# A change to a kernel

A Trainium2 kernel in Tile. Each change is traced through the code before it is run; then its result is given, and at the end why.

## The inputs

From the reference program:

~~~python
D_MODEL = 1024
BATCH = 1
SEQ = 1024
DEPTH = 1
CTX_LEN = 256
GRID_W = 64
N_MOD = 6
D_FF = 4 * D_MODEL
CHUNK = 64
NORM_EPS = 1e-6
HY_C = D_MODEL // 4
HY_ORDER = 2
HY_SHORT = 3
HY_EMB = 33
HY_FH = 64
HY_DECAY_TARGET = 1e-2
HY_FAST_PCT = 0.3
HY_SLOW_PCT = 1.5
GLA_H = 4
GLA_VW = 3 * D_MODEL // 8
GLA_KW = GLA_VW // 2
GLA_DK = GLA_KW // GLA_H
GLA_DV = GLA_VW // GLA_H
GLA_RANK = 16
GLA_TAU = 16.0
GDN_H = 4
GDN_W = 3 * D_MODEL // 8
GDN_D = GDN_W // GDN_H
GDN_SHORT = 7
D_MIX = HY_C + GLA_VW + GDN_W
HY_IN = 3 * HY_C
GLA_IN = 2 * GLA_KW + 2 * GLA_VW + 2 * GLA_RANK
GDN_IN = 4 * GDN_W + 4 * GDN_H
IN_SIZES = (HY_IN, GLA_IN, GDN_IN)
N_IN = HY_IN + GLA_IN + GDN_IN
kernel_name = 'hybrid_hyena_gla_gdn_prefix_dit'
F32 = jnp.float32
_drawn_inputs = setup_inputs
def setup_inputs(seed: int = 0) -> dict:
    key = jax.random.key(seed)
    ks = iter(jax.random.split(key, 32))
    nrm = lambda shape, std: std * jax.random.normal(next(ks), shape, F32)
    dt = jnp.exp(jax.random.uniform(next(ks), (DEPTH, 2, GDN_H), F32, math.log(1e-3), math.log(1e-1)))
    return {
        'x': nrm((BATCH, SEQ, D_MODEL), 1.0),
        'c': nrm((BATCH, D_MODEL), 1.0),
        'ctx': nrm((BATCH, CTX_LEN, D_MODEL), 1.0),
        'c_ctx': nrm((D_MODEL,), 1.0),
        'norm1_g': 1.0 + nrm((DEPTH, D_MODEL), 0.05),
        'norm2_g': 1.0 + nrm((DEPTH, D_MODEL), 0.05),
        'w_mod': nrm((DEPTH, D_MODEL, N_MOD * D_MODEL), D_MODEL ** -0.5),
        'b_mod': nrm((DEPTH, N_MOD * D_MODEL), 0.02),
        'w_in': nrm((DEPTH, D_MODEL, N_IN), D_MODEL ** -0.5),
        'w_out': nrm((DEPTH, D_MIX, D_MODEL), D_MIX ** -0.5),
        'hy_conv_w': nrm((DEPTH, HY_SHORT, HY_IN), HY_SHORT ** -0.5),
        'hy_conv_b': nrm((DEPTH, HY_IN), 0.02),
        'hy_f_w1': nrm((DEPTH, HY_EMB, HY_FH), HY_EMB ** -0.5),
        'hy_f_b1': nrm((DEPTH, HY_FH), 0.02),
        'hy_f_w2': nrm((DEPTH, HY_FH, HY_FH), HY_FH ** -0.5),
        'hy_f_b2': nrm((DEPTH, HY_FH), 0.02),
        'hy_f_w3': nrm((DEPTH, HY_FH, HY_ORDER * 2 * HY_C), 0.05 * HY_FH ** -0.5),
        'hy_sin_freq': 1.0 + nrm((DEPTH, 2, HY_FH), 0.05),
        'hy_d': nrm((DEPTH, HY_ORDER, HY_C), 1.0),
        'gla_w_a2': nrm((DEPTH, 2, GLA_RANK, GLA_KW), GLA_RANK ** -0.5),
        'gla_b_a': nrm((DEPTH, 2, GLA_KW), 0.02),
        'gla_norm_g': 1.0 + nrm((DEPTH, GLA_DV), 0.05),
        'gdn_conv_w': nrm((DEPTH, GDN_SHORT, 3 * GDN_W), GDN_SHORT ** -0.5),
        'gdn_a_log': jnp.log(jax.random.uniform(next(ks), (DEPTH, 2, GDN_H), F32, 1.0, 16.0)),
        'gdn_dt_bias': dt + jnp.log(-jnp.expm1(-dt)),
        'gdn_norm_g': 1.0 + nrm((DEPTH, GDN_D), 0.05),
        'w_mlp1': nrm((DEPTH, D_MODEL, D_FF), D_MODEL ** -0.5),
        'w_mlp2': nrm((DEPTH, D_FF, D_MODEL), D_FF ** -0.5),
        'final_norm_g': 1.0 + nrm((D_MODEL,), 0.05),
    }
def setup_inputs(seed=0):
    import zlib
    import numpy as np
    out = dict(_drawn_inputs(seed))
    spreads = {}
    factors = {'hy_conv_b': 2.95,
     'hy_sin_freq': 2.868,
     'gla_b_a': 8.0,
     'gla_norm_g': 5.043,
     'gdn_norm_g': 4.804,
     'hy_f_b2': 3.681}
    for name, (base, spread) in spreads.items():
        noise = np.random.default_rng([zlib.crc32(name.encode()), seed]).standard_normal(out[name].shape)
        drawn = base * np.exp(spread * noise) if base else spread * noise
        out[name] = __import__('jax').numpy.asarray(drawn.astype(out[name].dtype))
    for name, factor in factors.items():
        out[name] = (out[name] * factor).astype(out[name].dtype)
    return out
~~~

## The kernel

This version passes the check below. Parts that the changes do not touch are left out, as marked.

~~~python
import math
from contextlib import ExitStack, contextmanager
import numpy as np
import concourse.bass as bass
from concourse import mybir
F32 = mybir.dt.float32
F32R = mybir.dt.float32r
I32 = mybir.dt.int32
AF = mybir.ActivationFunctionType
ALU = mybir.AluOpType
PSUM = bass.MemoryType.PSUM
DRAM = bass.MemoryType.DRAM
ADD, SUB, MUL, MIN, MAX = ALU.add, ALU.subtract, ALU.mult, ALU.min, ALU.max
D = 1024
L = 1024
# ... lines 16 to 18 left out
_VC = {}
# ... lines 20 to 27 left out
PIX = {n: i for i, n in enumerate(PIECES)}
# ... lines 29 to 47 left out
def consts():
# ... lines 49 to 64 left out
    for nm, a in (("fw", fw), ("iv", iv)):
        a = a.reshape(128, 2, 4, 512)[:, :, list(CLASSES)]
# ... lines 67 to 74 left out
    c["gmask"] = np.ascontiguousarray(np.tile(np.concatenate([g[:32, :, :32], g[32:, :, 32:]]), (2, 1, 1))).astype(np.float32)
# ... lines 76 to 93 left out
def layout(x, c, ctx, c_ctx, norm1_g, norm2_g, w_mod, b_mod, w_in, w_out, hy_conv_w, hy_conv_b, hy_f_w1, hy_f_b1, hy_f_w2, hy_f_b2,
# ... lines 95 to 97 left out
    A = {}
    pk = lambda v, k: np.ascontiguousarray(v.reshape(k, 128).T)
    A["xT"] = np.ascontiguousarray(x[0].T.reshape(8, 128, L))
    A["ctxT"] = np.ascontiguousarray(ctx[0].T.reshape(8, 128, CTX).transpose(1, 0, 2))
    A["cc"] = np.ascontiguousarray(np.stack([c[0].reshape(8, 128).T, c_ctx.reshape(8, 128).T], axis=-1))
    A["wmod"] = np.ascontiguousarray(w_mod[0].reshape(8, 128, 3, 2, 1024).transpose(2, 0, 3, 1, 4))
    W = w_in[0].reshape(8, 128, -1)
    win = np.zeros((len(PIECES), 128, 8, 128), f)
    for i, segs in enumerate(piece_cols()):
        for o, s, n in segs:
            win[i, :, :, o:o + n] = W[:, :, s:s + n].transpose(1, 0, 2)
    A["win"] = win.reshape(len(PIECES), 128, 1024)
    blocks = lambda t, n: np.ascontiguousarray(t.reshape(n, 2, 4, 128, 2, 512).transpose(0, 3, 1, 4, 2, 5)).reshape(n, 128, 2, 2, 2048)
    A["wout"] = blocks(w_out[0].reshape(8, 128, 8, 128).transpose(2, 1, 0, 3), 1)
    A["w1"] = blocks(w_mlp1[0].reshape(8, 128, 32, 128).transpose(2, 1, 0, 3), 4)
    A["w2"] = blocks(w_mlp2[0].reshape(4, 8, 128, 8, 128).transpose(0, 3, 2, 1, 4), 4)
    v = np.zeros((128, NV), f)
    def put(n, a, rows=slice(None)):
# ... lines 116 to 125 left out
    for hh in range(2):
        put("glaba", ba[:, :, hh, :].transpose(2, 0, 1).reshape(48, 4), slice(64 * hh, 64 * hh + 48))
# ... lines 128 to 130 left out
    for d in range(2):
        put("alog", gdn_a_log[0, d][:, None], slice(64 + 32 * d, 68 + 32 * d))
        put("dtb", gdn_dt_bias[0, d][:, None], slice(64 + 32 * d, 68 + 32 * d))
    put("fvec", np.stack([hy_f_b1[0], hy_f_b2[0], hy_sin_freq[0, 0], hy_sin_freq[0, 1]], axis=-1), slice(0, 64))
# ... lines 135 to 139 left out
    A["vecs"] = v
    A["fw1"] = np.ascontiguousarray(hy_f_w1[0])
    A["fw2"] = np.ascontiguousarray(hy_f_w2[0])
    A["fw3"] = np.ascontiguousarray(hy_f_w3[0])
# ... lines 144 to 146 left out
    A["wa2"] = wa.reshape(48, 2, 128)
    return A
# ... lines 149 to 164 left out
PSG = 3
# ... lines 166 to 177 left out
class Build:
    def __init__(self, tc, I, out, dbg=None):
        self.tc, self.nc, self.I, self.out, self.dbg = tc, tc.nc, I, out, dbg or {}
    def show(self, name, ap):
        if name in self.dbg:
            o = self.dbg[name]
            assert tuple(o.shape) == tuple(ap.shape), (name, o.shape, ap.shape)
            self.nc.sync.dma_start(o, ap)
    def mm(self, out, lhsT, rhs, start=True, stop=True, more=False):
        return self.nc.tensor.matmul(out, lhsT=lhsT, rhs=rhs, start=start, stop=stop, skip_group_check=more)
    def mm3(self, out, a, b, start, stop, more=False):
        self.mm(out, a[0], b[0], start, False, more)
        self.mm(out, a[0], b[1], False, False, more)
        self.mm(out, a[1], b[0], False, stop, more)
    def eng(self, key, i=0):
        return {"v": self.nc.vector, "p": self.nc.gpsimd, "a": self.nc.scalar}[ENG[key][i]]
    def copy(self, key, i, out, a):
        e = self.eng(key, i)
        (e.copy if ENG[key][i] == "a" else e.tensor_copy)(out, a)
    def twice(self, key, i, out, a):
        if ENG[key][i] == "a":
            self.nc.scalar.mul(out, a, 2.0)
        else:
            self.tt(out, a, a, ADD, self.eng(key, i))
# ... lines 202 to 206 left out
    def tt(self, out, a, b, op, eng=None):
        return (eng or self.nc.vector).tensor_tensor(out, a, b, op)
# ... lines 209 to 211 left out
        return (eng or self.nc.vector).tensor_scalar(out, a, s1, s2, op0=op0, op1=op1)
    def stt(self, out, a, s, b, op0, op1, eng=None):
        return (eng or self.nc.vector).scalar_tensor_tensor(out, a, s, b, op0=op0, op1=op1)
    def act(self, out, a, f, bias=0.0, scale=1.0):
        if not isinstance(bias, float) or bias == 0.0:
            return self.nc.scalar.activation(out, a, f, bias=bias, scale=scale)
        return self.nc.scalar.activation(out, a, f, bias=self.cst(bias)[:a.shape[0], :], scale=scale)
# ... lines 219 to 229 left out
    def vec(self, n, i=None, rows=slice(None)):
        o, w = _VC[n]
        return self.vecs[rows, o:o + w] if i is None else self.vecs[rows, o + i:o + i + 1]
    def transpose(self, out, in_):
        p0, p1 = in_.base_partition(), in_.base_partition() + in_.shape[0]
        self.nc.tensor.transpose(out, in_, self.ident[p0:p1, p0:p1])
    def split(self, hi, lo, src, he=None, le=None):
        if he is None:
            self.nc.scalar.copy(hi, src)
# ... lines 239 to 244 left out
    def load_w(self, src):
        nc = self.nc
        st = self.W.tile([128, 1024], F32, name="ws", bufs=self.ws)
# ... lines 248 to 252 left out
    def run(self):
        tc, nc = self.tc, self.nc
        self._cst, self.y, self.nT, self.nS, self.rooms = {}, [], 0, 0, {i: i - 9 for i in range(4)}
        with ExitStack() as es:
# ... lines 257 to 262 left out
            self.ones = self.cp.tile([128, 128], F32, name="ones")
            nc.gpsimd.memset(self.ones, 1.0)
            self.A1 = self.cp.tile([128, 8], F32, name="A1")
            self.A1c = self.cp.tile([128, 8], F32, name="A1c")
            self.A2 = self.cp.tile([128, 8], F32, name="A2")
            self.dram()
            def tp(name, bufs, right=False, **k):
                p = tc.tile_pool(reuse_waits="tile", name=name, bufs=bufs, side="right" if right else "left", **k)
# ... lines 271 to 277 stand in the diff
            self.psb, self.pss, self.psd = psb[1], pss[1], psd[1]
            p0 = tp("p0", 1, True)
            self.p0 = p0[1]
            self.filter_load()
            self.mod_start()
            self.norm_load()
            nc.sync.dma_start(self.fw3, self.I["fw3"])
# ... lines 285 to 288 left out
            for _ in self.mod_group(0, self.psb, "psb", self.W, ("wl", "wh")):
# ... lines 290 to 299 left out
            for n_ in SEQ[0].split():
                piece(n_)
                for _ in range(MODN):
                    next(mods, None)
            for _ in mods:
                pass
            close(mw, h, psm, pss, lv)
# ... lines 307 to 316 left out
            self.inverse_start(ia[1])
            dw = tp("dw", 1, True)
            dec = self.gla_decays(dw[1])
            rest = [dec[int(n)] if n.isdigit() else (lambda n=n: (self.gate_piece if n[1] == "g" else piece)(n)) for n in SEQ[2].split()]
            self.rounds([self.inverse([X[2 * i + j]["NT"] for j in range(2)], (ia, ib)[i][1], psi[1], f"psi{i}") for i in range(2)], rest, EVERY)
            close(psi, dw, ib, ia)
            close(psb, cv, w, act)
# ... lines 324 to 333 stand in the diff
            close(g, lv, pss)
            hp, w, nl, psl, pss = tp("hp", 1), tp("W2", 1), tp("nl", 1, True), ps("psl", 4, True), ps("psg", PSG, True)
            self.pss = pss[1]
            self.HP, self.W, self.N, self.psl = hp[1], w[1], nl[1], psl[1]
            gates = self.load_gates([self.HP.tile([128, L], F32, name=f"h{i}") for i in range(GF, GF + 3)], "dg")
            self.load_y(range(5))
            self.gates = gates
            self.y += gates
            self.gdn_loops(X)
            close(nl, n, pss, psl)
# ... lines 344 to 370 left out
    def mod_group(self, g, psum, pname, wpool, wnames):
        nc = self.nc
        ps = psum.tile([128, 512], F32, name=pname)
        for kt in range(8):
            for hf in range(2):
                w = wpool.tile([128, 1024], F32, name=wnames[hf])
                nc.sync.dma_start(w, self.I["wmod"][g, kt, hf])
                for q2 in range(2):
                    q = 2 * hf + q2
                    self.mm(ps[32 * q:32 * q + 32, :], self.cs32[:, kt, :], w[:, 512 * q2:512 * q2 + 512], kt == 0, kt == 7)
            yield
        ms = wpool.tile([128, 1024], F32, name=wnames[0])[:, :512]
        nc.scalar.copy(ms, ps)
# ... lines 384 to 387 left out
        o, _ = _VC["bmod"]
# ... lines 389 to 392 left out
    def mod_rest(self, psum, pool):
        for g in (1, 2):
            yield from self.mod_group(g, psum, "psd", pool, ("mw", "mw"))
        self.stt(self.A2, self.modT[:, 32:40, 0], 1.0, self.vec("n2"), ADD, MUL)
# ... lines 397 to 407 left out
    def filter_features(self):
# ... lines 409 to 415 left out
        def layer(w, src, bi, fi):
            h = P.tile([64, 1024], F32, name="fh", bufs=2)
            for hf in range(2):
                ps = self.psd.tile([128, 512], F32, name="psd")[:64, :]
                self.mm(ps, w, src[:, 512 * hf:512 * hf + 512])
                a = P.tile([128, 512], F32, name="hd", bufs=2)[:64, :]
                k = P.tile([128, 512], F32, name="hd", bufs=2)[:64, :]
                self.ts(a, ps, self.vec("fvec", bi, slice(0, 64)), ADD, self.vec("fvec", fi, slice(0, 64)), MUL)
# ... lines 424 to 432 left out
    def filters(self):
# ... lines 434 to 437 left out
        for i, op in enumerate((ADD, SUB)):
            self.tt(w3[:, :, i, :], v3[:, :, 0, :], v3[:, :, 1, :], op)
        T = {}
        for ri, r in enumerate(CLASSES):
            fw = []
            for i, k in enumerate("hl"):
# ... lines 444 to 448 left out
            for o in range(2):
                S = []
                for mt in range(2):
                    ps = self.pss.tile([128, 512], F32, name="pss")
                    self.mm(ps, hv[:, r, 128 * mt:128 * mt + 128], w3[:, o].rearrange("p d c -> p (d c)"))
                    hd = P.tile([128, 2, 256], F32, name="hd", bufs=2)
                    self.tt(hd, ps.rearrange("p (a b) -> p a b", a=2), dec[:, mt:mt + 1, :].broadcast_to([128, 2, 256]), MUL)
                    if r == 0 and mt == 0:
                        ps = self.pss.tile([128, 512], F32, name="pss")[0:1, 0:256]
                        self.mm(ps, hv[:, 0, 0:1], v3[:, o, 0, :])
                        for i in range(2):
                            self.tt(hd[0:1, i, :], ps, dec[0:1, 0, :], MUL)
                    S.append([P.tile([128, 2, 256], F32R, name="S" + k, bufs=2) for k in "hl"])
                    self.split(S[mt][0], S[mt][1], hd, le=self.eng("Sl", 4 * ri + 2 * o + mt))
                def spectrum(cs, sd):
                    ps = self.pss.tile([128, 512], F32, name="pss")
                    for kt in range(2):
                        for mt in range(2):
                            self.mm3(ps[:, 256 * kt:256 * kt + 256], (fw[0][:, kt, mt, cs, :], fw[1][:, kt, mt, cs, :]), (S[mt][0][:, sd, :], S[mt][1][:, sd, :]),
# ... lines 468 to 470 left out
                for cs, sd in ((0, 0), (1, 1)) if r % 2 == 0 else ((0, 0), (1, 1), (1, 0), (0, 1)):
                    ps = spectrum(cs, sd)
                    if r < 2:
                        T[o, r, cs, sd] = new()
                        nc.scalar.copy(T[o, r, cs, sd], ps)
# ... lines 476 to 481 left out
        for o in range(2):
            t = lambda *k: T[(o,) + k]
            for g, k, a, b, op in ((0, 0, t(0, 0, 0), t(1, 0, 0), ADD), (0, 1, t(0, 1, 1), t(1, 1, 1), ADD),
                                   (2, 0, t(2, 0, 0), t(1, 1, 0), SUB), (2, 1, t(2, 1, 1), t(1, 0, 1), ADD)):
                f = P.tile([128, 512], F32, name=("hd", "ft")[k], bufs=2)
                u = 8 * o + 4 * (g > 0) + 2 * k
                self.tt(f, a, b, op, self.eng("ft", u))
                self.tt(a, a, b, SUB if op == ADD else ADD, self.eng("ft", u + 1))
# ... lines 490 to 496 stand in the diff
        self.x = [tile("alo7"), tile("alo6")] + [self.lvt()[:, :L] for _ in range(4)]
        self.x += [self.CH.tile([128, L], F32, name="ch") for _ in range(2)]
        for k in range(8):
            (nc.scalar if k % 2 else nc.sync).dma_start(self.x[k], self.I["xT"][k])
        self.cx = [t[:, :L].rearrange("p (a b) -> p a b", b=CTX) for t in self.room]
        for i in range(2):
            nc.scalar.dma_start(self.cx[i], self.I["ctxT"][:, 4 * i:4 * i + 4, :])
    def norm_stats(self):
# ... lines 505 to 509 left out
        for a, b in ((0, 512), (512, 1024), (1024, 1280)):
            ps = self.pss.tile([128, 512], F32, name="pss")[:, :b - a]
            for k in range(8):
# ... lines 513 to 516 left out
                self.mm(ps, self.ones, sq, k == 0, k == 7)
# ... lines 518 to 520 left out
            if b == L:
                for k, x in enumerate(self.x):
                    self.tt(x, x, rl, MUL, self.eng("xr", k))
        for x in self.cx:
            self.tt(x, x, rc.unsqueeze(1).broadcast_to([128, 4, CTX]), MUL)
    def norm_apply(self):
        self.stt(self.A1, self.modT[:, 8:16, 0], 1.0, self.vec("n1"), ADD, MUL)
        self.stt(self.A1c, self.modT[:, 8:16, 1], 1.0, self.vec("n1"), ADD, MUL)
        self.hh, self.hl, self.chh, self.chl = [], [], [], []
        for k in range(8):
            self.ts(self.x[k], self.x[k], self.A1[:, k:k + 1], MUL, self.modT[:, k, 0:1], ADD)
            self.parts(self.x[k], self.act_pool, f"ahi{k}", f"alo{k}", 1, self.hh, self.hl, ENG["pl"][k] == "p")
# ... lines 533 to 537 left out
    def parts(self, x, pool, hname, lname, bufs, his, los, pool_lo):
        sh = list(x.shape)
# ... lines 540 to 542 left out
    def proj(self, n, ctx=False):
        w = self.load_w(self.I["win"][PIX[n]])
        res = []
        for a, b in ((0, 512), (512, 1024)) + (((1024, 1280),) if ctx else ()):
            ps = self.psb.tile([128, 512], F32, name="psb")[:, :b - a]
            for k in range(8):
                if a < L:
                    r = (self.hh[k][:, a:b], self.hl[k][:, a:b])
                else:
                    r = (self.chh[k // 4][:, k % 4, :], self.chl[k // 4][:, k % 4, :])
                ks = slice(128 * k, 128 * k + 128)
# ... lines 554 to 560 left out
    def taps(self, res, taps, wname, i, bias):
# ... lines 562 to 564 left out
        for a, b, ps in res:
            self.act(acc[:, a:b], ps, AF.Identity, bias=bias if bias is not None else 0.0, scale=w(hw))
        for a, b, ps in res:
            av, zv = [x.rearrange("p (r c) -> p r c", c=64 if a < L else CTX) for x in (acc[:, a:b], ps)]
            n = av.shape[2]
# ... lines 570 to 596 left out
    def gla_piece(self, n):
# ... lines 598 to 601 left out
        with self.sooner(URGENT):
            for a, b, ps in res:
                if ctx:
                    nc.scalar.copy(t[:, a:b], ps)
                else:
                    nc.scalar.mul(t[:, a:b], ps, 48 ** -0.5)
# ... lines 608 to 614 left out
    def to_tokens(self, acc, nt):
        for t0 in range(0, nt, 4):
# ... lines 617 to 620 left out
            self.nc.scalar.copy(acc[:, 128 * t0:128 * (t0 + m)], ps)
    def gla_start(self, p, G):
        load = lambda n, sh, src: (lambda t: (self.nc.sync.dma_start(t, src), t)[1])(G.tile(sh, F32, name=n, bufs=2 if n == "qT" else 1))
        if p == 0:
            self.gmask = load("gmask", [128, 7, 32], self.I["gmask"])
        return dict(kT=load("kT", [128, LC], self.dz[f"gk{p}"]), qT=load("qT", [128, L], self.dz[f"gq{p}"]))
    def gla_decays(self, P):
# ... lines 628 to 636 left out
        def one(p, d):
            if not x:
                start()
            g, t = [self.CV.tile([128, LC], F32, name="acc", bufs=2) for _ in range(2)]
            ba = self.vec("glaba", 2 * d + p)
            for a, b in ((0, 512), (512, 1024), (1024, 1280)):
                ps = self.psb.tile([128, 512], F32, name="psb")[:, :b - a]
                self.mm(ps, wa2[32 * d:32 * d + 16, p, :], x["ab"][32 * d:32 * d + 16, a:b])
# ... lines 645 to 653 left out
    def gla_pair(self, p, mid, G):
        nc = self.nc
        x = self.gla_start(p, G)
        kT, qT = x["kT"], x["qT"]
        both = G.tile([128, 2 * LC], F32, name="cum")
        cum = [both[:, :LC], both[:, LC:]]
        for d in range(2):
            nc.sync.dma_start(cum[d], self.dcum[p][d])
        c64 = lambda t: t.rearrange("p (a b) -> p a b", b=64)
        bf, rb = cum
        tot = (c64(bf)[:, :, 63:64], c64(rb)[:, :, 0:1])
        yield
        AA = G.tile([128, 2, 2, 8, 32], F32, name="A")
# ... lines 667 to 683 stand in the diff
                    self.tt(v(ek)[:, :, 1, :], rm.broadcast_to([128, nb, s]), v(rb)[:, :, 1, :], SUB, self.eng("ekr", 7 * p + li))
                    self.act(ek[:, :L], ek[:, :L], AF.Exp, scale=1.0 / 16)
# ... lines 686 to 704 stand in the diff
        nc.sync.dma_start(vt, self.dvt[:, :, 192 * p:192 * p + 192])
        S = [G.tile([128, 16, 96], F32, name=f"S{d}") for d in range(2)]
        kts = []
        for d in range(2):
            self.act(dec[:, d, :], tot[d][:, :, 0], AF.Exp, scale=1.0 / 16)
            e = self.lvt()
            self.tt(c64(e), tot[d].broadcast_to([128, 20, 64]), c64(cum[d]), SUB, self.eng("te", 2 * p + d))
            self.act(e, e, AF.Exp, scale=1.0 / 16)
            self.tt(e, e, kT, MUL, self.eng("ke", 2 * p + d))
            kt = self.lvt([128, 10, 128])
            kts.append(kt)
            for t0, nt in ((0, 4), (4, 4), (8, 2)):
                pt = self.pss.tile([128, 512], F32, name="pss")
                for u in range(nt):
                    self.transpose(pt[:, 128 * u:128 * u + 128], e[:, 128 * (t0 + u):128 * (t0 + u) + 128])
                self.copy("kt", 2 * p + d, kt[:, t0:t0 + nt, :], pt[:, :128 * nt].rearrange("p (a b) -> p a b", b=128))
        order = [[16, 17, 18, 19] + list(range(15)), [19, 18, 17, 16] + list(range(15, 0, -1))]
        cur = [None, None]
        for s0 in (0, 10):
            for d in range(2):
                ch = order[d][s0:s0 + 10]
                ps = [self.pss.tile([128, 512], F32, name="pss") for _ in range(2)]
                for i, n in enumerate(ch):
                    r = slice(64 * (n % 2), 64 * (n % 2) + 64)
                    for hh in range(2):
                        self.mm(ps[n % 2][64 * hh:64 * hh + 64, 96 * (i // 2):96 * (i // 2) + 96], kts[d][r, n // 2, 64 * hh:64 * hh + 64],
                                vt[r, n // 2, 96 * hh:96 * hh + 96])
                for i, n in enumerate(ch):
                    if n == 19 and d == 0:
                        o = S[0][:, 0, :]
                    elif n == 16 and d == 1:
                        o = S[1][:, 15, :]
                    elif n < 16:
                        o = S[d][:, n + 1 if d == 0 else n - 1, :]
                    else:
                        o = G.tile([128, 96], F32, name="sc", bufs=2)
                    u = ps[n % 2][:, 96 * (i // 2):96 * (i // 2) + 96]
                    if cur[d] is None:
                        nc.vector.tensor_copy(o, u)
                    else:
# ... lines 745 to 752 stand in the diff
                for off in range(2):
                    c = 32 * (1 - b if off else b)
# ... lines 755 to 775 stand in the diff
            self.act(sq[:, :768], og[:, t:t + 4, :].rearrange("p t e -> p (t e)"), AF.Square)
            nc.vector.tensor_reduce(ss[:, 2 * t:2 * t + 8], sq[:, :768].rearrange("p (t e) -> p t e", e=96), axis=mybir.AxisListType.X, op=ADD)
        self.act(ss, ss, AF.Sqrt, bias=EPS, scale=1.0 / 96)
        nc.vector.reciprocal(ss, ss)
        ov = og.rearrange("p t (h e) -> p (t h) e", h=2)
        self.tt(ov, ov, ss.unsqueeze(2).broadcast_to([128, 16, 96]), MUL, self.eng("ov", p))
        if p == 0:
            self.copy("mid", 0, mid, og[:, :, 128:])
        else:
            m = AA.rearrange("p o h t i -> p (o h t i)").rearrange("p (t e) -> p t e", t=8)
            self.copy("mid", 1, m[:, :, :64], mid)
            self.copy("mid", 2, m[:, :, 64:], og[:, :, :64])
        for i, src in ((0, og[:, :, :128]),) if p == 0 else ((1, m), (2, og[:, :, 64:])):
            gate = self.lvt()[:, :L]
            nc.sync.dma_start(gate, self.dz[f"gg{i}"])
            for hf in range(2):
                ps = self.pss.tile([128, 512], F32, name="pss")
                for u in range(4):
                    self.transpose(ps[:, 128 * u:128 * u + 128], src[:, 4 * hf + u, :])
                c = slice(512 * hf, 512 * hf + 512)
                self.stt(gate[:, c], ps, self.vec("glagn", i), gate[:, c], MUL, MUL)
            nc.sync.dma_start(self.dy[2 + i], gate)
    def gdn_rows(self, room):
        nc = self.nc
        hv = slice(64, 128)
# ... lines 801 to 820 left out
        for d, r in ((0, slice(64, 96)), (1, slice(96, 128))):
            last = c128(g)[r, :, 127:128] if d == 0 else c128(g)[r, :, 0:1]
            self.tt(c128(gl)[r], last.broadcast_to([32, 10, 128]), c128(g)[r], SUB)
        col = {}
        for i, (nm, src, off) in enumerate((("G", g, 0), ("GL", gl, 0), ("LB", sg, 4))):
            c = col[nm] = cols[:, 80 * i:80 * i + 80].rearrange("p (t d h) -> p t d h", t=10, d=2)
            for t0, nt in ((0, 8), (8, 2)):
# ... lines 828 to 830 left out
                for d in range(2):
                    nc.vector.tensor_copy(c[:, t0:t0 + nt, d, :], ps[:, :64 * nt].rearrange("p (t e) -> p t e", e=64)[:, :, 32 * d + off:32 * d + off + 4])
# ... lines 833 to 845 left out
    def gdn_start(self, P):
# ... lines 847 to 854 left out
        for i, n in enumerate(("nG", "kg", "sEG", "sNEG")):
            E[n] = E["cols"][:, i]
        return X
    def gdn_prep(self, hd, NT):
        nc, A, E = self.nc, self.TM, self.E
        bank = lambda: self.psp.tile([128, 512], F32, name="psp")
        hc = slice(96 * hd, 96 * hd + 96)
        k, q = A.tile([128, 10, 96], F32, name="k"), A.tile([128, 8, 96], F32, name="q")
        for n, t in (("k", k), ("q", q)):
            nc.scalar.dma_start(t, self.dtok[n][:, :, hc])
        ss, r = [A.tile([128, 18], F32, name=n) for n in ("ss", "rs")]
# ... lines 866 to 871 left out
        for t, o, nt, eng in ((k, 0, 10, self.eng("pk", hd)), (q, 10, 8, self.eng("pq", hd))):
            self.tt(t, t, r[:, o:o + nt].unsqueeze(2).broadcast_to([128, nt, 96]), MUL, eng)
        for d in range(2):
            kd = A.tile([128, 10, 96], F32, name="kd", bufs=2)
            self.tt(kd, k, E["kg"][:, :, d, hd:hd + 1].broadcast_to([128, 10, 96]), MUL, self.eng("kd", 2 * hd + d))
            nc.sync.dma_start(self.dkn[d][:, :, hc], kd)
        AT = []
        for d in range(2):
            dm = A.tile([128, 8, 128], F32, name="dm", bufs=3)
            db = NT[d]
            row = self.drow[32 * d + hd:32 * d + hd + 1, :]
            nc.scalar.dma_start(dm.rearrange("p t i -> p (t i)"), row[:, :L].broadcast_to([128, L]))
            nc.scalar.dma_start(db[:, 8:].rearrange("p t i -> p (t i)"), row[:, L:].broadcast_to([128, CTX]))
# ... lines 885 to 887 left out
            for x, t0, m in ((db[:, 8:], 8, 2), (dm, 0, 8)):
                self.tt(x, x, E["tri"][:, d:d + 1, :].broadcast_to([128, m, 128]), ADD, self.eng("tri", 4 * hd + 2 * d + (m == 8)))
# ... lines 890 to 892 left out
        for ta in range(0, 10, 2):
# ... lines 894 to 899 left out
            KQ = A.tile([96, 512], F32, name="KQ", bufs=2)[:, :2 * w]
            self.copy("KQ", 5 * hd + ta // 2, KQ, ps[:96, :2 * w])
            nc.sync.dma_start(self.dKQ[hd][:, 256 * ta:256 * ta + 2 * w], KQ)
            ps = bank()
            for tt in range(2):
                c = w * tt
                self.mm(ps[:, w * tt:w * tt + w], KQ[:, c:c + 128], KQ[:, c:c + w])
# ... lines 907 to 914 left out
    def inverse_start(self, P):
        nc, E = self.nc, self.E
        for n, shape, src, dt, eng in (("sel", [128, 16, 128], self.I["sel"], F32R, nc.gpsimd), ("eye", [128, 2, 16], self.I["eye16"], F32, nc.scalar)):
            E[n] = P.tile(shape, dt, name=n)
            eng.dma_start(E[n], src)
    def rounds(self, gens, fill=(), every=1):
        n, fill = 0, list(fill)
# ... lines 922 to 939 left out
        self.on = self.N.tile([128, 8, 384], F32, name="on")
# ... lines 941 to 957 left out
    def head_gate(self, o, tiles, P, gates, gn):
# ... lines 959 to 968 left out
        for i in range(2):
            ov = o[:, i, :].rearrange("p (h e) -> p h e", h=4)
            self.tt(ov, ov, ss[:, i, :].unsqueeze(2).broadcast_to([128, 4, 96]), MUL)
        yield
        a, b = tiles
        for i in range(3):
            ps = self.pss.tile([128, 512], F32, name="pss")[:, :256]
# ... lines 976 to 980 left out
    def gdn_head(self, hd, step, NT, ecol):
        nc, N, E = self.nc, self.N, self.E
        hc = slice(96 * hd, 96 * hd + 96)
        on = self.on[:, :, 96 * hd:96 * hd + 96]
        bank = lambda: self.psl.tile([128, 512], F32, name="psl")
        S = None
        for st in range(10):
# ... lines 988 to 994 left out
            if not first:
# ... lines 996 to 1002 left out
                for d in range(2):
                    for j in range(1 if ctx else 2):
                        self.mm(ps[:, 192 * d + 96 * j:192 * d + 96 * j + 96], kq[:, d, 128 * j:128 * j + 128], S[:, d, :])
# ... lines 1006 to 1015 left out
            for d in range(2):
                self.mm(ps[:, 96 * d:96 * d + 96], NT[d][:, ts[d], :], r[d])
# ... lines 1018 to 1020 left out
            self.copy("u", hd, vn, pv)
            yield
            if st < 9:
                S2 = N.tile([96, 2, 96], F32, name=f"S{hd}", bufs=2)
                if not first:
                    for d in range(2):
                        self.times("S2", 2 * hd + d, S2[:, d, :], S[:, d, :], ecol[:96, d, ts[d]:ts[d] + 1])
                pn = bank()
                for d in range(2):
                    self.mm(pn[:96, 96 * d:96 * d + 96], kv[:, 1, d, hc], vn[:, d, :])
# ... lines 1031 to 1036 left out
                S = S2
            yield
            if not ctx:
                pa = bank()
                for d in range(2):
                    self.mm(pa[:, 96 * d:96 * d + 96], at[:, d, :], vn[:, d, :])
# ... lines 1043 to 1051 left out
    def inverse(self, NTs, A, psi, pname):
        g = int(pname[-1])
        yield from self.inverse_(NTs, A, psi, pname, g)
    def inverse_(self, NTs, A, psi, pname, g):
# ... lines 1056 to 1058 left out
        tile = lambda nm, a, n=npb: A.tile([128, n, a], F32, name=nm)
        quad = q0, q1, q2, q3 = [slice(32 * i, 32 * i + 32) for i in range(4)]
        lo, hi = slice(0, 64), slice(64, 128)
        m0, m1 = self.vec("m0"), self.vec("m1")
        halves = ((0, slice(0, nf), 1), (1, slice(nf, npb), -1))
        bank = lambda n, e: psi.tile([128, 512], F32, name=pname)[:, :n * e].rearrange("p (n e) -> p n e", e=e)
        hs = lambda h: slice(nh * h, nh * h + nh)
        C = tile("i0", 32)
        for d, ds, _ in halves:
            for h in range(2):
                for qi, qd in enumerate(quad):
                    o, i = C[qd, ds, :][:, hs(h), :], NTs[h][d][qd, :, 32 * qi:32 * qi + 32]
                    self.copy("C", 8 * g + 4 * h + qi, o, i)
        off = tile("i1", 32, nf)
        self.ts(off[:, :, 16:32], C[:, :nf, 16:32], m0, MUL, eng=self.eng("off", 2 * g))
        self.ts(off[:, :, 0:16], C[:, nf:, 0:16], m1, MUL, eng=self.eng("off", 2 * g + 1))
        work = A.tile([128, 2, 2, 16, nf], F32, name="i2")
        Lc, Y = work[:, 0], work[:, 1]
        for d, ds, st in halves:
# ... lines 1078 to 1080 left out
        Lp = A.tile([128, 2, 2, 16, nf], F32R, name="i3")
        Lh, Ll = Lp[:, 0], Lp[:, 1]
        self.split(Lh, Ll, Lc)
        for d in range(2):
            self.copy("Y", 2 * g + d, Y[:, d], E["eye"][:, d, :].unsqueeze(2).broadcast_to([128, 16, nf]))
        for j in range(15):
# ... lines 1087 to 1091 left out
            for d in range(2):
                ps = pq[:, d] if both else psi.tile([128, 512], F32, name=pname)[:, :nf * m].rearrange("p (e n) -> p e n", e=m)
                s = E["sel"][:, j if d == 0 else 15 - j, :]
                self.mm(ps, s, Lh[:, d, j + 1:, :], d == 0 or not both, False)
                self.mm(ps, s, Ll[:, d, j + 1:, :], False, d == 1 or not both)
                if not both:
                    self.tt(t[:, d], ps, Y[:, d, j:j + 1, :].broadcast_to([128, m, nf]), MUL)
            yield
            if both:
                self.tt(t, pq, Y[:, :, j:j + 1, :].broadcast_to([128, 2, m, nf]), MUL)
# ... lines 1102 to 1112 left out
        self.copy("T32", 2 * g, T32[:, :nf, 0:16], mix[0][:, :, 0:16])
        self.copy("T32", 2 * g + 1, T32[:, nf:, 16:32], mix[0][:, :, 16:32])
        V = tile("i0", 32, nf)
        for a, w in ((0, 10), (10, 10)):
            ps = bank(w, 32)
            for n in range(w):
                for qd in quad:
                    self.mm(ps[qd, n, :], off[qd, a + n, :], Y16[qd, a + n, :])
            yield
            self.copy("V", 2 * g + a // 10, V[:, a:a + w, :], ps)
            yield
        for a, w in ((0, 10), (10, 10)):
            ps = bank(w, 32)
            for n in range(w):
                for qd in quad:
                    self.mm(ps[qd, n, :], V[qd, a + n, :], mix[1][qd, a + n, :])
            yield
            c = slice(a, a + w)
# ... lines 1131 to 1135 left out
        for h in range(2):
# ... lines 1137 to 1141 left out
            for t in range(nh):
                self.mm(ps[q1, t, :], F_[q0, t, 32:64], Y32[q0, of + t, :])
                self.mm(ps[q3, t, :], F_[q2, t, 96:128], Y32[q2, of + t, :])
                self.mm(ps[q0, t, :], B_[q1, t, 0:32], Y32[q1, ob + t, :])
                self.mm(ps[q2, t, :], B_[q3, t, 64:96], Y32[q3, ob + t, :])
            yield
            self.copy("V64", 2 * g + h, V64, ps)
            yield
            pu = bank(nh, 32)
            for t in range(nh):
                f, b = of + t, ob + t
                self.mm(pu[q0, t, :], V64[q1, t, :], T32[q1, f, :])
                self.mm(pu[q2, t, :], V64[q3, t, :], T32[q3, f, :])
                self.mm(pu[q1, t, :], V64[q0, t, :], T32[q0, b, :])
                self.mm(pu[q3, t, :], V64[q2, t, :], T32[q2, b, :])
            yield
            nc.vector.transpose(Yh[q1, :, 0:32], pu[q0])
            nc.vector.transpose(Yh[q2, :, 32:64], pu[q3])
            for n, (o, i) in enumerate(((F_[q0, :, 32:64], pu[q0]), (F_[q2, :, 96:128], pu[q2]), (B_[q1, :, 0:32], pu[q1]), (B_[q3, :, 64:96], pu[q3]))):
                self.copy("pu", 8 * g + 4 * h + n, o, i)
            for d, o in ((0, of), (1, ob)):
                for qi, qd in enumerate(quad):
                    self.copy("NT", 16 * g + 8 * h + 4 * d + qi, NTs[h][d][qd, :, 32 * qi:32 * qi + 32], T32[qd, o:o + nh, :])
            for qi, qd in enumerate(quad):
                o = of if qi < 2 else ob
                self.copy("Yh", 8 * g + 4 * h + qi, Yh[qd, :, 32 * (qi % 2):32 * (qi % 2) + 32], Y32[qd, o:o + nh, :])
            yield
        for h in range(2):
# ... lines 1170 to 1172 left out
            for a, m in ((0, 8), (8, 2)):
                ps = bank(m, 64)
                for n in range(m):
                    self.mm(ps[hi, n, :], F_[lo, a + n, 64:128], Yh[lo, a + n, :])
                    self.mm(ps[lo, n, :], B_[hi, a + n, 0:64], Yh[hi, a + n, :])
                yield
                self.copy("V128", 4 * g + 2 * h + (a > 0), V[:, a:a + m, :], ps)
                yield
            for a, m in ((0, 8), (8, 2)):
                ps = bank(m, 64)
                for n in range(m):
                    self.mm(ps[lo, n, :], V[hi, a + n, :], F_[hi, a + n, 64:128])
                    self.mm(ps[hi, n, :], V[lo, a + n, :], B_[lo, a + n, 0:64])
                yield
                nc.scalar.copy(F_[lo, a:a + m, 64:128], ps[lo])
                nc.vector.tensor_copy(B_[hi, a:a + m, 0:64], ps[hi])
    def load_y(self, which):
        for i in which:
            self.y.append(self.HP.tile([128, L], F32, name=f"h{i + 3 if i >= GF else i}"))
        for c in range(2):
            for i in which:
                if i < 4 or c == 0:
                    s = slice(512 * c, 512 * c + 512) if i < 4 else slice(0, L)
                    YQ(self.nc).dma_start(self.y[i][:, s], self.dy[i][:, s])
    def hyena(self):
# ... lines 1198 to 1202 left out
        for i in range(4):
            t = self.lvt()
# ... lines 1205 to 1209 left out
    def long_conv(self, o, y, B):
        nc, H = self.nc, self.H
        flat = lambda t: t.rearrange("p a b -> p (a b)")
        bank = lambda: self.pss.tile([128, 512], F32, name="pss")
# ... lines 1214 to 1227 left out
        for kt in range(2):
            for half in range(2):
                fw = table("fw", kt, half).rearrange("p j s (m c k) -> p j s m c k", m=2, c=2)
                for j in range(2):
# ... lines 1232 to 1237 left out
                    nc.scalar.copy(flat(B[kt][CLASSES[i]]), ps)
        for kt in range(2):
            W = self.spectra(o, kt, B[kt])
            for half in range(2):
                iv = table("iv", kt, half).rearrange("p j s (c m) -> p j s c m", c=2)
                for j in range(2):
# ... lines 1244 to 1247 left out
                    for ct in range(2):
                        cc = slice(128 * ct, 128 * ct + 128)
# ... lines 1250 to 1259 left out
        for ct in range(2):
            for hf in range(2):
                g = flat(B[0][2 * ct + hf])
                cols = slice(512 * hf, 512 * hf + 512)
                nc.sync.dma_start(g, self.dz[f"hy{2 + 2 * o + ct}"][:, cols])
                self.tt(y[ct][:, cols], y[ct][:, cols], g, MUL, self.eng("yg", 4 * o + 2 * ct + hf))
    def spectra(self, o, kt, b):
# ... lines 1267 to 1280 left out
        for g, (z, t) in enumerate(((b[3], b[5]), (b[0], b[1]), (b[6], b[2]), (b[4], b[5]))):
            both = lambda k: f[:, g, k:k + 1, :].broadcast_to([128, 2, 256])
# ... lines 1283 to 1304 left out
    def weights(self, src, order):
        gp = self.nc.gpsimd
        at, todo, tiles = {}, [list(t) for t in PLANS[order]], {}
# ... lines 1308 to 1328 left out
        def get(i, p):
            return self.operand(self.W, "S", 4, tiles[at[i]][:, 512 * p:512 * p + 512], gp)
        return get, begin, lambda i: further(at[i])
    def stage(self, src, order, moving, take, after=None, last=None, first=None):
# ... lines 1333 to 1350 left out
        for n, i in enumerate(order):
            begin_w(n + 2)
            if last and n == 6:
                s = [w(i, p) for p in range(4)]
                for j in range(2):
                    c = slice(256 * j, 256 * j + 256)
                    for p in range(4):
                        ps, _ = bank(i, p)
                        for k in range(4):
                            ks = slice(128 * k, 128 * k + 128)
# ... lines 1361 to 1422 left out
        def add(ps, m, c, s=slice(0, 512)):
# ... lines 1424 to 1437 left out
        def take(i, p, ps, s=slice(0, 512)):
# ... lines 1439 to 1462 left out
        ps = self.psb.tile([128, 512], F32, name="psb")
# ... lines 1464 to 1468 left out
        ps = self.psb.tile([128, 512], F32, name="psb")
# ... lines 1470 to 1554 left out
~~~

## The check

Each version is built for the chip and then run in the instruction-level simulator with its race detector on. The run must end, and the outputs must be finite and agree with the reference within bounds. A version can fail by a data race, a semaphore race, a deadlock, NaN or inf, wrong values, a read of memory that it has not written, or a refusal by the build. The simulator fills memory that was never written with NaN and refuses most reads of bytes that still belong to an earlier tile. Tile gives a tile its slot at its first write; tiles of one tag take their slots in the order in which the code first writes them, while other ready work may be reordered; a deadlock over slots is found when the kernel is built. The race detector takes semaphore waits and drains, with what follows from them, as order. Queue order serves between TensorE's matmuls and transposes, except in the row-tile case below; on another engine it does not order a compute instruction's write after an earlier compute instruction's read, whatever the distance. It also counts as data races, when nothing orders them, two engines on one PSUM bank and 32-partition quadrant, reads included; two matmuls from different row tiles of one tiling mode into one bank and quadrant; and two Pool instructions in which different Q7 cores both read or both write the same 16 partitions, the cores being counted from each operand's start partition. A wait on an engine's compute instruction covers its earlier compute instructions. Most reads of SBUF or PSUM bytes last written under another tensor's name are refused, padding included.

## Change 1, to the kernel above

~~~diff
--- before.py
+++ after.py
@@ -271,7 +271,7 @@
                 return p, p.__enter__()
             close = lambda *ps: [p[0].__exit__(None, None, None) for p in ps]
             ps = lambda name, bufs, right=False: tp(name, bufs, right, space=PSUM)
-            self.ws = 1
+            self.ws, self.lvs = 1, 4
             act, w, cv, ch, lv = tp("act", 1), tp("W", 2), tp("cv", 1), tp("ch", 2), tp("lv", 4, True)
             self.act_pool, self.W, self.CV, self.CH, self.LV = act[1], w[1], cv[1], ch[1], lv[1]
             psb, psd, pss, psm = ps("psb", 3), ps("psd", 1), ps("pss", 3, True), ps("psm", 1, True)
@@ -324,10 +324,10 @@
             lv, g, pss = tp("lv2", 4), tp("gla", 1), ps("pss2", 4)
             self.LV, self.pss = lv[1], pss[1]
             mid = g[1].tile([128, 8, 64], F32, name="mid")
-            self.bd = [g[1].tile([128, 16, 2, 64], F32, name=f"bd{i}") for i in range(2)]
-            for t in self.bd:
-                for hh in range(2):
-                    nc.gpsimd.memset(t[64 * hh:64 * hh + 64, :, 1 - hh, :], 0.0)
+            self.lvs = 6
+            self.bd = g[1].tile([128, 16, 2, 64], F32, name="bd")
+            for hh in range(2):
+                nc.gpsimd.memset(self.bd[64 * hh:64 * hh + 64, :, 1 - hh, :], 0.0)
             pairs = [self.gla_pair(p, mid, g[1]) for p in range(2)]
             for p in PAIRS:
                 next(pairs[p], None)
@@ -490,7 +490,7 @@
                 nc.sync.dma_start(self.dF[o][:, :, g, k, :], f.rearrange("p (a b) -> p a b", a=2))
                 nc.sync.dma_start(self.dF[o][:, :, g + 1, k, :], a.rearrange("p (a b) -> p a b", a=2))
     def lvt(self, shape=(128, LC), dt=F32):
-        return self.LV.tile(list(shape), dt, name="lv", bufs=4)
+        return self.LV.tile(list(shape), dt, name="lv", bufs=self.lvs)
     def norm_load(self):
         nc = self.nc
         tile = lambda n: self.act_pool.tile([128, L], F32, name=n)
@@ -667,17 +667,15 @@
         A = [AA[:, i] for i in range(2)]
         halves = [slice(64 * hh, 64 * hh + 64) for hh in range(2)]
         for li, s in enumerate((32, 16, 8, 4, 2, 1, 0)):
-            bd = self.bd[li % 2]
+            eq = self.lvt()
             if s:
-                eq = self.lvt()
                 v = lambda t: t[:, :L].rearrange("p (a h s) -> p a h s", h=2, s=s)
                 nb = L // (2 * s)
                 fm, rm = v(bf)[:, :, 0, s - 1:s], v(rb)[:, :, 1, 0:1]
                 self.tt(v(eq)[:, :, 0, :], v(rb)[:, :, 0, :], rm.broadcast_to([128, nb, s]), SUB, self.eng("eqf", 7 * p + li))
                 self.tt(v(eq)[:, :, 1, :], v(bf)[:, :, 1, :], fm.broadcast_to([128, nb, s]), SUB, self.eng("eqr", 7 * p + li))
                 self.act(eq[:, :L], eq[:, :L], AF.Exp, scale=1.0 / 16)
-                for hh, r in enumerate(halves):
-                    self.tt(bd[r, :, hh, :], c64(eq)[r, :16, :], c64(qT)[r, :, :], MUL, self.eng(f"qh{hh}", 7 * p + li))
+                self.tt(eq[:, :L], eq[:, :L], qT, MUL, self.eng("qh0", 7 * p + li))
                 if s > 1:
                     ek = self.lvt()
                     self.tt(v(ek)[:, :, 0, :], fm.broadcast_to([128, nb, s]), v(bf)[:, :, 0, :], SUB, self.eng("ekf", 7 * p + li))
@@ -686,19 +684,20 @@
                     self.tt(ek[:, :L], ek[:, :L], kT[:, :L], MUL, self.eng("kk", 7 * p + li))
                 keys = ek if s > 1 else kT
             else:
-                for hh, r in enumerate(halves):
-                    self.twice(f"qd{hh}", p, bd[r, :, hh, :], c64(qT)[r, :, :])
-            ps = self.pss.tile([128, 512], F32, name="pss").rearrange("p (h t i) -> p h t i", h=2, i=32)
+                nc.scalar.mul(eq[:, :L], qT, 2.0)
+            ps = [self.pss.tile([128, 512], F32, name="pss")[:, :256].rearrange("p (t i) -> p t i", i=32) for _ in range(2)]
             for n in range(16):
                 for b in range(2):
-                    c = 32 * (b if li else 1 - b)
+                    c = 64 * n + 32 * (b if li else 1 - b)
                     r = 64 * (n % 2) + 32 * b
-                    self.mm(ps[r:r + 32, :, n // 2, :], keys[:, 64 * n + 32 * b:64 * n + 32 * b + 32], bd[:, n, :, c:c + 32])
-            if li < 2:
-                self.copy("A", 2 * p + li, A[li], ps)
-            else:
-                m = self.gmask[:, li:li + 1, :].bitcast(I32).broadcast_to([128, 16, 32])
-                nc.vector.copy_predicated(A[1].rearrange("p h t i -> p (h t) i"), m, ps.rearrange("p h t i -> p (h t) i"))
+                    for hh, hr in enumerate(halves):
+                        self.mm(ps[hh][r:r + 32, n // 2, :], keys[hr, 64 * n + 32 * b:64 * n + 32 * b + 32], eq[hr, c:c + 32])
+            for hh in range(2):
+                if li < 2:
+                    self.copy("A", 2 * p + li, A[li][:, hh], ps[hh])
+                else:
+                    m = self.gmask[:, li:li + 1, :].bitcast(I32).broadcast_to([128, 8, 32])
+                    nc.vector.copy_predicated(A[1][:, hh], m, ps[hh])
         yield
         dec = G.tile([128, 2, 20], F32, name="dec")
         vt = G.tile([128, 10, 192], F32, name="vt")
@@ -745,8 +744,8 @@
                         self.stt(o, cur[d], dec[:, d, n:n + 1], u, MUL, ADD)
                     cur[d] = o
         yield
-        ps = [self.pss.tile([128, 512], F32, name="pss")[:, :384].rearrange("p (t e) -> p t e", e=192) for _ in range(4)]
-        A2 = self.bd[0].rearrange("p (t h) c i -> p t h c i", h=2)
+        ps = [self.pss.tile([128, 512], F32, name="pss")[:, :384].rearrange("p (t e) -> p t e", e=96) for _ in range(4)]
+        A2 = self.bd.rearrange("p (t h) c i -> p t h c i", h=2)
         for par in range(2):
             for b in range(2):
                 r = slice(64 * par + 32 * b, 64 * par + 32 * b + 32)
@@ -755,21 +754,19 @@
                     self.copy("A2", 8 * p + 4 * par + 2 * b + off, A2[r, :, :, par, c:c + 32], A[1 - off][r].rearrange("p h t i -> p t h i"))
         for t in range(8):
             for hh in range(2):
-                self.mm(ps[t // 2][:, t % 2, 96 * hh:96 * hh + 96], A2[:, t, hh].rearrange("p c i -> p (c i)"), vt[:, t, 96 * hh:96 * hh + 96],
-                        hh == 0 and t % 2 == 0, False)
+                self.mm(ps[2 * hh + t // 4][:, t % 4, :], A2[:, t, hh].rearrange("p c i -> p (c i)"), vt[:, t, 96 * hh:96 * hh + 96], t % 4 == 0, False)
         for d in range(2):
-            e, q2 = self.lvt(), self.bd[1 - d]
+            e = self.lvt()
             self.act(e[:, :L], cum[d][:, :L], AF.Exp, scale=1.0 / 16)
-            for hh, r in enumerate(halves):
-                self.tt(q2[r, :, hh, :], c64(e)[r, :16, :], c64(qT)[r, :, :], MUL, self.eng("q2", 4 * p + 2 * d + hh))
+            self.tt(e[:, :L], e[:, :L], qT, MUL, self.eng("q2", 4 * p + 2 * d))
             for t in range(8):
-                for hh in range(2):
+                for hh, hr in enumerate(halves):
                     for par, r in enumerate(halves):
                         n = 2 * t + par
-                        self.mm(ps[t // 2][r, t % 2, 96 * hh:96 * hh + 96], q2[:, n, hh, :], S[d][:, n, :], False, d == 1 and hh == 1 and t % 2 == 1)
+                        self.mm(ps[2 * hh + t // 4][r, t % 4, :], e[hr, 64 * n:64 * n + 64], S[d][hr, n, :], False, d == 1 and t % 4 == 3)
         og = vt[:, :8]
         for i in range(4):
-            self.copy("og", 4 * p + i, og[:, 2 * i:2 * i + 2, :], ps[i])
+            self.copy("og", 4 * p + i, og[:, 4 * (i % 2):4 * (i % 2) + 4, 96 * (i // 2):96 * (i // 2) + 96], ps[i])
         sq = self.lvt()
         ss = G.tile([128, 16], F32, name="ss")
         for t in range(0, 8, 4):
~~~

### Trace

**Step 1. The hunks.**
- H1: adds `self.lvs = 4` for pool `lv`.
- H2: `self.lvs = 6` for pool `lv2`. Tiles `bd0` and `bd1` become one tile `bd`. The Pool memset of `[64*hh:64*hh+64, :, 1-hh, :]` stays.
- H3: `lvt` takes `bufs=self.lvs`, tag `lv`.
- H4: `eq` is taken at every level and multiplied by `qT` in place; `bd` leaves the level loop.
- H5: level 6 fills `eq` with `nc.scalar.mul`. Two `pss` tiles per level, shape [128, 8, 32]. Matmuls contract over 64 partitions `hr`. Evacuation is per `hh`, and `copy_predicated` loses its `rearrange`.
- H6: the four output `ps` tiles are viewed [128, 4, 96]; `A2` views `bd`.
- H7: new bank index `2*hh + t//4`, new start and stop flags, `e` replaces `q2`, new `og` slices.

**Step 2. `lv` slots and space.** One slot is 1280 × 4 = 5120 B. Two more slots add 10240 B; the dropped `bd` tile frees 16 × 2 × 64 × 4 = 8192 B. Net growth is 2048 B per partition, and the total cannot be formed from the printed lines. A level holds `eq` and, for `s > 1`, `ek`, which `keys` names. At `s == 1`, `keys = kT`; at `s == 0`, `keys` still names `kT`. Both `kts` tiles are released by the state matmuls before the yield. Six slots cover this. `lv2` is a fresh pool, so each pool sees one `bufs` value for the tag.

**Step 3. Is `eq` written before it is read?** For `s > 0` the two `tt` lines write halves `h=0` and `h=1` of `eq[:, :L]`. For `s == 0`, `nc.scalar.mul(eq[:, :L], qT, 2.0)` writes all 1024 columns, SBUF to SBUF, legal on ScalarE. The highest read is n=15, `c = 960 + 32 = 992`, columns 992..1023. In `self.tt(eq[:, :L], eq[:, :L], qT, MUL, ...)` both inputs start at partition 0.

**Step 4. Level matmul values.** The old matmul contracted 128 partitions against a block-diagonal `bd`, so head `hh` came only from partitions `64*hh..64*hh+63`. The new one contracts `keys[hr, ...]` with `eq[hr, c:c+32]` directly. For li=0, n=0, b=0: c=32, r=0, t=0. For li=3, n=7, b=1: c=480, r=96, t=3. For li=6, n=15, b=1: c=992, r=96, t=7. The column equals the old `bd[:, n, :, c]` position `64n + c`. All 4 quadrants × 8 values of t are written, each by one `start=True, stop=True` matmul.

**Step 5. Row tiles in the level loop.** Do row tiles 0 and 64 share a bank? The Trainium skill, "PSUM — Partial Sum Buffer", states that writes from different row tiles of one tiling mode into one bank and quadrant collide. Here `ps[hh]` takes only `hr = halves[hh]`, and the two tiles are live together, so they are distinct banks. Slot reuse: `pss2` has 4 slots, two per level, and a reused slot waits on the evacuating copy, which waits on the last matmul. Closed by `ps[hh]`.

**Step 6. Evacuation engines.** `self.copy("A", 2*p + li, ...)` uses the same key as before, so the engine is one that read PSUM already. Each bank has a single reader.

**Step 7. `copy_predicated` operands.** The passing line flattened `A[1]` to `p (h t) i` and read a whole 512-column bank with a mask broadcast to [128, 16, 32]. There the output and source were contiguous and the mask had a zero step, so the three operands already differed in stride. The new operands are `A[1][:, hh]`, [128, 8, 32], contiguous 256 elements at offset 512 + 256·hh of `AA`; mask [128, 8, 32]; source [128, 8, 32] in PSUM. Shapes agree, the stride pattern is the same kind, only one tensor input is in PSUM, and both SBUF operands start at partition 0. `A[1][:, hh]` is first written at li=1.

**Step 8. `bd` as `A2`.** View `[p, t, h, c, i]`; the memset zeroes `c = 1-hh` on partitions `64*hh..`. The copies write `A2[r, :, :, par, c:c+32]` on partitions `64*par..`, that is `c == par`. Zeros and data together cover the tile. The old `q2 = self.bd[0]` overwrite is gone. Pair 1's copies follow pair 0's matmul reads as a write after read on one tile, which Tile tracks.

**Step 9. Output flags.** Bank `2*hh + t//4`, column block `t % 4`, 384 columns. At t=0 `start` is set for banks 0 and 2, at t=4 for banks 1 and 3, over 128 partitions. The blocks t%4 = 1..3 find clear bits and overwrite, the idiom that the same skill page gives for groups in disjoint columns. The `e` matmuls then add on set bits. `stop` fires at d=1, t=3 and t=7, once per `par`, on partition halves 0..63 and 64..127; the old flag also fired once per `par`. No matmul enters that half of that bank afterwards.

**Step 10. Output values.** The old contraction of `q2[:, n, hh, :]` with `S[d][:, n, :]` kept only partitions `hr`. The state matmuls wrote head `hh` to partitions `64*hh..`, so `S[d][hr, n, :]` is the right head. Both operands start at the same partition. For t=7, par=1: n=15, columns 960..1023 of `e`.

**Step 11. Row tiles in the output banks.** Bank 2 receives the `A2` matmuls (K=128, M=128, rows from 0) and then `e[64:128, ...]` matmuls (K=64, M=64, rows from 64). Is that two row tiles in one bank? The check counts the case only within one tiling mode; 128×128 and 64×64 are different modes. Within the 64×64 mode, banks 0 and 1 see only row tile 0, banks 2 and 3 only row tile 64. The check also says queue order serves between TensorE's matmuls and transposes "except in the row-tile case below". The lines do not show whether that reaches a full-array matmul followed by a 64-row tile, and the Trainium skill does not say what a mode change orders; "TensorE: Matmul & The Clock Gate" states that matmuls start and end in program order.

**Step 12. `og` copies.** i=0: t 0..3, head 0; i=1: t 4..7, head 0; i=2: t 0..3, head 1; i=3: t 4..7, head 1. This equals `i = 2*hh + t//4`. `og` aliases `vt[:, :8]`, read by the `A2` matmuls; each copy waits on later TensorE matmuls of its bank, which covers them. All 192 columns of 8 blocks are rewritten. The four `ps` tiles fill the 4 slots, as in the passing code, with no yield before the copies.

**Step 13. Slot deadlock.** Two `pss` tiles per level are released by copies that need those matmuls. No `pss` or `lv` tile is held across a yield, so none of them is held over the interleaving through `PAIRS`, whose value is left out.

**Step 14. Forecast.** No certain fault follows from the steps. The riskiest new access is `e[hr, ...]` at row tile 64 adding onto banks 2 and 3 after full-array matmuls; the index `ps[2 * hh + t // 4]` keeps each 64-row tile in its own banks. Next is the 2048 B of growth against an unknown margin. The version is expected to pass.

Verdict before the run: it passes the check (chance of passing: 66 in 100).

### Result

The version passed the check. It also gave the right result on a Trainium2 chip.

## Why change 1 passed

A near version failed with a data race:

~~~text
PsumBankConflict: PSUM bank conflict (core 0): PE WRITE(pss_6307) and the earlier PE WRITE(pss_6307) both use PSUM bank 0, partitions 0-31, and nothing orders them: the earlier instruction is PE instruction #3656 and engine PE is only synchronized with PE instructions through #3654. PSUM collision: two Tensor Engine matmuls from different row tiles (stationary operands at SBUF partitions 0 and 64, tiling mode 64x32) write the same PSUM bank quadrant (partitions 0-31 and 0-31) without ordering. The PE array runs different row tiles of one tiling mode concurrently; on trn2 this is NRT error 1004 (PSUM_COLLISION) at 4 or more fp32 columns per matmul and silently wrong sums at 1-2 columns.
[cut]
~~~

From that version to this one (the hunks that bear on the fault; 3 others are left out):

~~~diff
--- before.py
+++ after.py
@@ -683,5 +686,5 @@
             else:
                 nc.scalar.mul(eq[:, :L], qT, 2.0)
-            ps = self.pss.tile([128, 512], F32, name="pss").rearrange("p (h t i) -> p h t i", h=2, i=32)
+            ps = [self.pss.tile([128, 512], F32, name="pss")[:, :256].rearrange("p (t i) -> p t i", i=32) for _ in range(2)]
             for n in range(16):
                 for b in range(2):
@@ -689,10 +692,11 @@
                     r = 64 * (n % 2) + 32 * b
                     for hh, hr in enumerate(halves):
-                        self.mm(ps[r:r + 32, hh, n // 2, :], keys[hr, 64 * n + 32 * b:64 * n + 32 * b + 32], eq[hr, c:c + 32])
-            if li < 2:
-                self.copy("A", 2 * p + li, A[li], ps)
-            else:
-                m = self.gmask[:, li:li + 1, :].bitcast(I32).broadcast_to([128, 16, 32])
-                nc.vector.copy_predicated(A[1].rearrange("p h t i -> p (h t) i"), m, ps.rearrange("p h t i -> p (h t) i"))
+                        self.mm(ps[hh][r:r + 32, n // 2, :], keys[hr, 64 * n + 32 * b:64 * n + 32 * b + 32], eq[hr, c:c + 32])
+            for hh in range(2):
+                if li < 2:
+                    self.copy("A", 2 * p + li, A[li][:, hh], ps[hh])
+                else:
+                    m = self.gmask[:, li:li + 1, :].bitcast(I32).broadcast_to([128, 8, 32])
+                    nc.vector.copy_predicated(A[1][:, hh], m, ps[hh])
         yield
         dec = G.tile([128, 2, 20], F32, name="dec")
~~~

The easiest break was the level loop of `gla_pair`. Each matmul now takes `keys[hr, ...]` as its stationary operand, 64 partitions by 32 columns, with `hr` starting at 0 or 64. These are two row tiles of one tiling mode.

The rule comes from the message, and the Trainium skill, "PSUM — Partial Sum Buffer", agrees with it: such matmuls may not write one bank and quadrant unordered, and at 4 or more fp32 columns the chip raises error 1004. Each matmul here writes 32 columns.

The near version held one tile and wrote `ps[r:r + 32, hh, n // 2, :]`, so both values of `hh` landed in one bank on partitions `r` to `r + 31`. The message fits this: both writes to `pss_6307`, operands at partitions 0 and 64, mode 64x32, partitions 0-31. It names no source line; the pair is likely `hh` = 0 and 1 at `r` = 0.

The passing version takes two tiles, `for _ in range(2)`, and writes `ps[hh][r:r + 32, n // 2, :]`. Both are live together, so each row tile has its own bank.

The kernel before the change used the single tile too. There `keys[:, ...]` contracted all 128 partitions against the block-diagonal `bd`, so only one row tile wrote it.

The trace in hindsight. Step 5 decided it: `ps[hh]` gives row tiles 0 and 64 separate banks, which is what the near version lacked.

The result settles two doubts. The 2048 B of growth in step 2 fits, since the build accepted it. The doubt of step 11, a full-array matmul followed by a 64-row tile in one bank, drew no conflict in the check, and the chip run gave right values.

Steps 2, 6 and 13 rested on left-out lines: the value of `LC` and the pool totals, the `ENG` table, and `PAIRS`. Step 14 ranked the output banks as riskiest; the near version's failure lay in the level loop.

To carry over. When a change replaces a 128-partition contraction by matmuls on partition slices such as `keys[hr, ...]`, list the PSUM tile and quadrant that each row tile writes, and check that no two row tiles of one tiling mode share them unordered.
